# A change to a kernel

A Trainium2 kernel in raw Bass. Each change is traced through the code before it is run; then its result is given, and at the end why.

## The inputs

From the reference program:

~~~python
D_MODEL = 1024
BATCH = 1
SEQ = 256
DEPTH = 1
D_MIX = D_MODEL
ATTN_HEADS = 8
HEAD_DIM = 64
D_ATTN = ATTN_HEADS * HEAD_DIM
CONV_GROUPS = 8
D_CONV = D_MIX - D_ATTN
CONV_WIDTH = 3
IDX_HEADS = 8
IDX_DIM = 64
MAX_TOPK = 256
Q_BLOCK = 128
PEER_HEADS = 8
PEER_KEYS = 128
PEER_EXPERTS = PEER_KEYS * PEER_KEYS
PEER_HALF = 128
PEER_QDIM = 2 * PEER_HALF
PEER_TOPK = 16
EPS = 1e-6
SPLITS = [D_ATTN, D_ATTN, D_ATTN, D_CONV, D_CONV, D_CONV, IDX_HEADS * IDX_DIM, IDX_DIM, IDX_HEADS]
D_IN = sum(SPLITS)
DEPTH_2 = 2
N_Q_HEADS = 8
N_KV_HEADS = 2
ATTN_WIDTH = N_Q_HEADS * HEAD_DIM
KV_WIDTH = N_KV_HEADS * HEAD_DIM
WINDOW = 128
ATTN_BLOCK = 128
GMLP_GROUPS = 4
GMLP_GROUP_DIM = 128
GMLP_WIDTH = GMLP_GROUPS * GMLP_GROUP_DIM
CHUNK = 128
SPLITS_2 = (ATTN_WIDTH, KV_WIDTH, KV_WIDTH, ATTN_WIDTH,
          GMLP_WIDTH, GMLP_WIDTH, GMLP_WIDTH, D_MODEL, D_MODEL)
IN_WIDTH = sum(SPLITS_2)
ALPHA = (2 * DEPTH_2) ** 0.25
BETA = (8 * DEPTH_2) ** -0.25
LN_EPS = 1e-5
def setup_inputs(seed=0):
    out = dict(first_inputs(seed))
    for name, value in second_inputs(seed + 1).items():
        if name != "x":
            out[name + "_2"] = value
    return out
def setup_inputs(seed=0):
    import zlib
    import numpy as np
    out = dict(_drawn_inputs(seed))
    spreads = {}
    factors = {'norm2_w': 3.552,
     'q_norm_w': 8.0,
     'k_norm_w': 8.0,
     'conv_b': 8.0,
     'attn_out_norm_w': 4.049,
     'conv_out_norm_w': 4.512,
     'b_in_2': 8.0,
     'attn_sinks_2': 58.396,
     'gmlp_ln_g_2': 64.0,
     'gmlp_ln_b_2': 64.0,
     'b_spatial_2': 29.177,
     'b_out_2': 3.041}
    for name, (base, spread) in spreads.items():
        noise = np.random.default_rng([zlib.crc32(name.encode()), seed]).standard_normal(out[name].shape)
        drawn = base * np.exp(spread * noise) if base else spread * noise
        out[name] = __import__('jax').numpy.asarray(drawn.astype(out[name].dtype))
    for name, factor in factors.items():
        out[name] = (out[name] * factor).astype(out[name].dtype)
    return out
~~~

## The kernel

This version passes the check below. Parts that the changes do not touch are left out, as marked.

~~~python
from collections import namedtuple
from contextlib import ExitStack
import concourse.bass as bass
from concourse import mybir
ALU = mybir.AluOpType
ACT = mybir.ActivationFunctionType
AX = mybir.AxisListType.X
F32 = mybir.dt.float32
F32R = mybir.dt.float32r
I32 = mybir.dt.int32
U32 = mybir.dt.uint32
P = 128
# ... lines 13 to 15 left out
KC = D // P
# ... lines 17 to 34 left out
PAIRS = SLOTS - LOW_SLOTS
AHEAD = 2
EXPERTS = 4
N1W, N2W, B_ADA, CONV_W, CONV_B, ATT_W, CNV_W, Q_W, K_W, COLS = 0, 8, 16, 64, 76, 80, 84, 88, 89, 90
BQ, BK, BV, BUG, BZG, BZA, LCOLS = 0, 4, 5, 6, 10, 14, 18
GROUP_ROW = 512
def halves(name, n=512, chunks=KC, width=256):
    return [(name, at, min(width, n - at), chunks) for at in range(0, n, width)]
UNITS_1 = halves("iq") + [("idx", 0, 136, KC)]
for name in ("q", "k", "v", "cc", "cx", "cb"):
    UNITS_1 += halves(name)
UNITS_1 += halves("out", D)
MIX_UNITS = len(UNITS_1)
def queries_of(h):
    return ("wq", h * 2 * KEYS, 2 * KEYS, KC)
def keys_of(h):
    return ("sub", h * 2 * KEYS, 4 * KEYS, 1)
for h in range(0, EXPERT_HEADS, 2):
    UNITS_1 += [queries_of(h)] + ([queries_of(1)] if h == 0 else []) + [keys_of(h)] + ([queries_of(h + 1)] if h else [])
def columns_of(name, n):
    return [("columns", name, at, 0) for at in range(0, n, 2 * P)]
def rows_of(name, n, chunks):
    return [("rows", name, at, k) for at in range(0, n, 512) for k in range(0, chunks, 4)]
UNITS_2 = rows_of("vg", 512, KC) + columns_of("q", 512) + columns_of("kv", 2 * P) + columns_of("ug", 512) + columns_of("zg", 512) + \
    columns_of("za", 512) + rows_of("ga", D, KC) + rows_of("gg", D, KC) + rows_of("ba", D, HC) + rows_of("bg", D, HC) + rows_of("out", D, KC)
N1, N2 = len(UNITS_1), len(UNITS_2)
Piece = namedtuple("Piece", "unit column chunks place")
def pieces(units):
    out, place = [], 0
    for n, (name, at, width, chunks) in enumerate(units, BATCH):
        for j in range(width // P):
            out.append(Piece(n, j * P, chunks, place))
# ... lines 67 to 73 stand in the diff
assert len(LO_1) == len(PIECES_1)
def ada_column(n):
    return n if n >= 2 * KC else n // 2 + (KC if n % 2 == 0 else 0)
def raw_turn(n):
    return n - (n > OWN_UNIT)
def raw_unit(turn):
    return turn + (turn >= OWN_UNIT)
def starts(units):
    at = [0]
    for _, _, width, chunks in units:
        at.append(at[-1] + width * chunks)
    return at
AT_1 = starts(UNITS_1)
GROUP = 4
Use = namedtuple("Use", "name pieces tile owner")
def uses_of_layer():
    out, piece = [], 0
    def columns(name, n, owner="a"):
        nonlocal piece
        for _ in range(n):
            out.append(Use(name, (piece, piece + 1), None, owner))
            piece += 2
    def rows(name, n, chunks):
        nonlocal piece
        for _ in range(n):
            out.extend(Use(name, tuple(range(piece, piece + chunks // 2)), t, "d") for t in range(NT))
            piece += chunks // 2
    rows("vg", 1, KC)
    columns("q", 2)
    columns("kv", 1)
    columns("ug", 1)
    out.append(Use("vt", (), None, "a"))
# ... lines 106 to 160 left out
        self.n += 1
        ins.then_inc(self.sem, 1)
    def wait(self, back=0):
        self.eng.wait_ge(self.sem, self.n - back)
    def link(self, ins):
        self.mark(ins)
        self.wait()
def build(nc, a, out):
    ctx = ExitStack()
    with ctx:
        def sb(name, shape, dt=F32):
            return ctx.enter_context(nc.sbuf_tensor(name, shape, dt))
        def sem(name):
            return ctx.enter_context(nc.semaphore(name))
        wring = sb("wring", [P, RING, WUNIT])
        with ExitStack() as rounded_parts:
            whi, wlo = [rounded_parts.enter_context(nc.sbuf_tensor(n, [P, PRING, WPIECE], F32R)) for n in ("whi", "wlo")]
            xh, xl, yh, yl = [rounded_parts.enter_context(nc.sbuf_tensor(n, [P, KC, T], F32R)) for n in ("xh", "xl", "yh", "yl")]
        low_pairs = sb("low_pairs", [P, LOW_SLOTS, 2 * D])
        SPARE_AT = 7936
        with ExitStack() as spare_stack:
            spare_stack.enter_context(nc.sbuf_tensor("to_spare", [P, SPARE_AT], F32))
            spare_parts = spare_stack.enter_context(nc.sbuf_tensor("spare_parts", [P, 4, WPIECE], F32R))
        rows = sb("rows", [P, PAIRS, 2 * D])
        xT = sb("xT", [P, KC, T])
        hT = sb("hT", [P, KC, T])
        work = sb("work", [P, 8192])
        wsT = sb("wsT", [P, LAYERS * 4, P])
        pq = sb("pq", [P, 2, 2, T])
        sink = sb("sink", [P, LAYERS, HEADS])
        cols = sb("cols", [P, COLS])
# ... lines 192 to 197 stand in the diff
        mean = sb("mean", [P, P])
        blk = sb("blk", [P, P])
        rstd = sb("rstd", [P, T])
        smax = sb("smax", [P, NT, HEADS])
        ssum = sb("ssum", [P, NT, HEADS])
        ssink = sb("ssink", [P, NT, HEADS])
        warm = sb("warm", [P, 1])
        qk_root_, inv_q, inv_k = sb("qk_root_", [P, 2, NT * HEADS]), sb("inv_q", [P, NT, HEADS]), sb("inv_k", [P, NT * HEADS])
        inv_k_T, qk_weight = sb("inv_k_T", [P, P]), sb("qk_weight", [P, 1])
        ystat = sb("ystat", [P, NT, 2])
        top8 = sb("top8", [P, NT, 8])
        bn = sb("bn", [P, NT, 6])
        mv = sb("mv", [P, NT, 2])
        bn2 = sb("bn2", [P, NT, 2, 6])
        mv2 = sb("mv2", [P, NT, 2])
        flat = rows[:, :, :].rearrange("p r d -> p (r d)")
        class Area:
            def __init__(self, ap, at=0):
                self.ap, self.at = ap, at
            def take(self, n):
                self.at += n
                assert self.at <= self.ap.shape[1]
                return self.ap[:, self.at - n:self.at]
        r1 = Area(flat)
        ada = r1.take(ADA_RING * D).rearrange("p (s d) -> p s d", s=ADA_RING)
        p_buf = [r1.take(HEADS * P), r1.take(HEADS * T)]
        pt_buf = [r1.take(HEADS * P), r1.take(HEADS * T)]
        cbc = r1.take(D)
        y_place = Area(low_pairs[:, 6:, :].rearrange("p s d -> p (s d)"))
        sq = y_place.take(KC * T).rearrange("p (c t) -> p c t", t=T)
        cc = y_place.take(HC * T).rearrange("p (c t) -> p c t", t=T)
# ... lines 229 to 260 left out
        expert = [w3.take(PICKS).bitcast(I32) for _ in range(EXPERTS)]
        negtop = w3.take(1)
        gate = [w3.take(PICKS) for _ in range(EXPERTS)]
        gate_sum = [w3.take(1) for _ in range(EXPERTS)]
        gate_inv = [w3.take(1) for _ in range(EXPERTS)]
        dots = [w3.take(PICKS) for _ in range(2)]
        act_dots = [w3.take(PICKS) for _ in range(2)]
        weight = [w3.take(PICKS) for _ in range(2)]
        assert w3.at <= 4096
        count16 = sb("count16", [P, PICKS], I32)
# ... lines 271 to 309 left out
        aux = ctx.enter_context(nc.psum_tensor("aux", [P, 6, 512], F32))
        peer_sum = [aux[:, 2 + 2 * t:4 + 2 * t, :].rearrange("p b n -> p (b n)") for t in range(NT)]
        h2_tok = [pj[:, :, :].rearrange("p b n -> p (b n)"), aux[:, 0:2, :].rearrange("p b n -> p (b n)")]
        x_loaded, c_loaded, cols_loaded, par_loaded = sem("x_loaded"), sem("c_loaded"), sem("cols_loaded"), sem("par_loaded")
        w_loaded, own_unit_loaded = [sem(f"w_loaded{s}") for s in range(RING)], sem("own_unit_loaded")
        ada_loaded = [sem(f"ada_loaded{s}") for s in range(ADA_RING)]
        ada_used = sem("ada_used")
        last_ada_loaded, last_ada_used = sem("last_ada_loaded"), sem("last_ada_used")
        pool_chain, dve_chain, act_chain = sem("pool_chain"), sem("dve_chain"), sem("act_chain")
        const_ready = sem("const_ready")
# ... lines 320 to 322 left out
        mod_ready = sem("mod_ready")
# ... lines 324 to 378 left out
        def chunk_out(m, width=T):
            b, j, _, _ = SEATS_1[m]
# ... lines 381 to 384 left out
        def done(units, token_major):
            n, out = 0, []
            for name, at, width, _ in units:
# ... lines 388 to 398 left out
        def bank_free(pe, m):
            b, j, first, _ = SEATS_1[m]
# ... lines 401 to 511 left out
        def _(sp):
            sp.dma_start(xT[:, :, :], a["xT"].rearrange("c p t -> p c t")).then_inc(x_loaded, 16)
            def load_ada(n):
                if n >= ADA_RING:
                    sp.wait_ge(ada_used, n - ADA_RING + 1)
# ... lines 517 to 580 left out
                        was, q = divmod(unit - RING - N1, N2)
                        wait_lo(sp, was, 2 * q)
                        wait_lo(sp, was, 2 * q + 1)
                    s = raw_turn(unit) % RING
                    sp.dma_start(wring[:, s, :], a["w2"][l, n]).then_inc(w_loaded[s], 16)
            for t in range(NT):
                for c in range(2):
                    sp.wait_ge(x_normed, (LAYERS - 1) * 2 * NT + 2 * t + c + 1)
                    sp.dma_start(out[tile_of(t), half(c)], res[:, t, half(c)]).then_inc(stored, 16)
            sp.wait_ge(stored, 16 * 2 * NT)
        @block.gpsimd
        def _(pool):
            chain = Chain(pool, pool_chain)
            pool.memset(eps[:, 0:1], RMS_EPS).then_inc(const_ready, 1)
            pool.memset(eps[:, 1:2], LN_EPS).then_inc(const_ready, 1)
            pool.memset(ones[:, :], 1.0).then_inc(const_ready, 1)
            pool.memset(mean[:, :], 1.0 / D).then_inc(const_ready, 1)
            chain.link(pool.memset(ident[:, :], 0.0))
            pool.affine_select(out=ident[:, :], in_=ident[:, :], compare_op=ALU.not_equal, fill=1.0, base=0,
                               pattern=[[-1, P]], channel_multiplier=1).then_inc(const_ready, 1)
            chain.link(pool.memset(blk[:, :], 1.0))
            pool.affine_select(out=blk[:, 0:DH], in_=blk[:, 0:DH], compare_op=ALU.is_ge, fill=0.0, base=DH - 1,
                               pattern=[[0, DH]], channel_multiplier=-1).then_inc(const_ready, 1)
            pool.affine_select(out=blk[:, DH:], in_=blk[:, DH:], compare_op=ALU.is_ge, fill=0.0, base=-DH,
                               pattern=[[0, DH]], channel_multiplier=1).then_inc(const_ready, 1)
            pool.iota(count16[:, :], pattern=[[1, PICKS]], base=0, channel_multiplier=0).then_inc(const_ready, 1)
            pool.memset(u[:, :, 0:2], 0.0).then_inc(const_ready, 1)
            chain.link(pool.memset(spread, 0.0))
            pool.affine_select(out=spread.rearrange("p (c s d) -> p c s d", s=2, d=DH), in_=spread.rearrange("p (c s d) -> p c s d", s=2, d=DH),
                               compare_op=ALU.not_equal, fill=1.0, base=0, pattern=[[2, NT * HC], [1, 2], [0, DH]],
                               channel_multiplier=-1).then_inc(const_ready, 1)
            for t in range(NT):
# ... lines 613 to 624 stand in the diff
            pool.affine_select(out=wsT[:, :, :], in_=wsT[:, :, :], compare_op=ALU.is_ge, fill=0.0, base=0,
                               pattern=[[0, LAYERS * 4], [1, P]], channel_multiplier=-1).then_inc(const_ready, 1)
            base = 4 + 2 + 4 + 4 + NT
            for c in range(HC):
                pool.wait_ge(taken_act, base + 4 + c + 1)
                pool.tensor_tensor(u[:, c, 2:], u[:, c, 2:], cc[:, c, :], ALU.mult).then_inc(u_ready, 1)
            for g in range(NT * EXPERT_HEADS):
                pool.wait_ge(routed, g + 1)
                for j in range(PICKS):
                    n = g * PICKS + j
                    if n == LAST_ADA_SLOT:
                        pool.wait_ge(last_ada_used, KC)
                    if n >= SLOTS:
                        pool.wait_ge(pair_used, n - SLOTS + 1)
                    pool.indirect_dma_start(
                        out=pair(n), out_offset=None, in_=a["peer_uv"],
                        in_offset=bass.IndirectOffsetOnAxis(ap=expert[g % EXPERTS][:, j:j + 1], axis=0)) \
                        .then_inc(pair_loaded[n % SLOTS], 16)
            pool.iota(distance, pattern=[[-1, T]], base=P, channel_multiplier=1).then_inc(bias_iota, 1)
            pool.wait_ge(bias_lin, HEADS)
            chain.link(pool.affine_select(out=bias8[:, :, :], in_=bias8[:, :, :], compare_op=ALU.is_ge, fill=MASKED,
                                          base=P, pattern=[[0, HEADS], [-1, T]], channel_multiplier=1))
            pool.affine_select(out=bias8[:, :, :], in_=bias8[:, :, :], compare_op=ALU.is_ge, fill=MASKED,
                               base=-1, pattern=[[0, HEADS], [1, T]], channel_multiplier=-1).then_inc(bias_ready, 1)
            for l in range(1, LAYERS):
                pool.wait_ge(late_rows_loaded, 16 * (l + 1))
                pool.wait_ge(x_normed, l * 2 * NT)
                for t in range(NT):
                    pool.wait_ge(x_turned, (l - 1) * 2 * NT + 2 * t + 2)
                    chain.link(pool.tensor_scalar(res[:, t, :], res[:, t, :], ALPHA, None, ALU.mult))
                    pool.tensor_tensor(res[:, t, :], res[:, t, :], out_row, ALU.add).then_inc(residual, 1)
        @block.scalar
        def _(act):
            chain = Chain(act, act_chain)
            act.dma_start(cbc, a["c"].partition_broadcast(P).rearrange("p o d -> p (o d)")).then_inc(c_loaded, 16)
# ... lines 660 to 667 stand in the diff
            act.wait_ge(sums, 1)
            nc.scalar.activation(rstd[:, :], aux[:, 0, 0:T], ACT.Sqrt, bias=eps[:, 0:1], scale=1.0 / D).then_inc(std_ready, 1)
            rounded = [0]
            def round_to(n):
                for k in range(rounded[0], n):
# ... lines 673 to 680 stand in the diff
            round_to(2)
            act.dma_start(wsT[:, :, :], a["wsT"].rearrange("g s t -> s g t")).then_inc(par_loaded, 16)
            act.dma_start(sink[:, :, :].rearrange("p l h -> p (l h)"),
                          a["sink"].partition_broadcast(P).rearrange("p o d -> p (o d)")).then_inc(par_loaded, 16)
            act.dma_start(lcol[:, :, :], a["lcol"]).then_inc(par_loaded, 16)
            taken = [0]
            def take(dst, width=T, sq_to=None):
                m = taken[0]
                taken[0] += 1
                chunk_wait(act, m)
                if sq_to is not None:
                    nc.scalar.activation(sq_to, chunk_out(m, width), ACT.Square).then_inc(qk_sq, 1)
                nc.scalar.copy(dst, chunk_out(m, width)).then_inc(taken_act, 1)
            for c in range(4):
                take(iqT[:, c, :])
            take(ikT)
            take(iw[:, :, :].rearrange("p n h -> p (n h)"), width=NT * HEADS)
            round_to(3)
            for b in range(6):
                act.wait_ge(idx_raw, b + 1)
                dst = relu[0][:, b * 512:(b + 1) * 512] if b < 2 else relu[1][:, (b - 2) * 512:(b - 1) * 512]
                nc.scalar.activation(dst, aux[:, b, :], ACT.Relu).then_inc(idx_relu, 1)
            round_to(4)
            for c in range(4):
                take(qn[:, c, :], sq_to=sq[:, c, :])
                if c % 2:
                    round_to(c + 5)
            for c in range(4):
                take(kn[:, c, :], sq_to=sq[:, 4 + c, :])
                if c % 2:
                    round_to(c + 9)
            def qk_root(n):
                act.wait_ge(qk_sum, n + 1)
                nc.scalar.activation(qk_root_[:, n, :], aux[:, n, 0:NT * HEADS], ACT.Sqrt, bias=eps[:, 0:1], scale=1.0 / DH).then_inc(qk_std, 1)
# ... lines 715 to 726 left out
            def exps(s, buf, t, l=None, scale=None):
                act.wait_ge(s["negmax"], at(l, NT, t + 1))
                for h in range(HEADS):
                    nc.scalar.activation(probs(buf, t, h), probs(buf, t, h), ACT.Exp, bias=smax[:, t, h:h + 1],
# ... lines 731 to 754 left out
            for t in range(NT):
                act.wait_ge(att1["y_sq"], t + 1)
                nc.scalar.activation(ystat[:, t, 1:2], ystat[:, t, 0:1], ACT.Sqrt, bias=eps[:, 0:1], scale=1.0 / 512) \
                    .then_inc(att1["y_std"], 1)
            act.wait_ge(conv_sum, 1)
            nc.scalar.activation(rstd[:, :], aux[:, 4, 0:T], ACT.Sqrt, bias=eps[:, 0:1], scale=1.0 / 512).then_inc(conv_std, 1)
            for t in range(NT):
                ts = slice(t * P, (t + 1) * P)
                act.wait_ge(att1["y_turned"], t + 1)
                for c in range(HC):
                    nc.scalar.activation(yaT[:, c, ts], aux[:, 2 + t, c * P:(c + 1) * P], ACT.Copy,
                                         scale=cols[:, ATT_W + c:ATT_W + c + 1]).then_inc(att1["y_done"], 1)
# ... lines 767 to 781 left out
            for t, ts in enumerate(halves_):
                act.wait_ge(sums, 2 + t)
                nc.scalar.activation(rstd[:, ts], aux[:, 2 + t, 0:P], ACT.Sqrt, bias=eps[:, 0:1], scale=1.0 / D).then_inc(std_ready, 1)
            def shift(t):
                for c in range(KC):
                    act.wait_ge(h_scaled, (1 + t) * KC + c + 1)
                    h = hT[:, c, halves_[t]]
                    nc.scalar.activation(h, h, ACT.Identity, bias=mod[:, 3 * KC + c:3 * KC + c + 1]).then_inc(h_ready, 1)
# ... lines 790 to 808 left out
            def gate_exps(g):
                act.wait_ge(routed, g + 1)
                nc.scalar.activation(gate[g % EXPERTS], top, ACT.Exp, bias=negtop, accum_out=gate_sum[g % EXPERTS]).then_inc(gate_exp, 1)
# ... lines 812 to 820 left out
            for g in range(NT * EXPERT_HEADS):
                for k, (first, size) in enumerate(groups_of(g)):
# ... lines 823 to 826 left out
                    for j in range(first, first + size):
                        if g:
                            act.wait_ge(pair_used, (g - 1) * PICKS + j + 1)
                        nc.scalar.activation(diag[:, j, :], ident[:, :], ACT.Copy, scale=weight[g % 2][:, j:j + 1]).then_inc(diag_ready, 1)
# ... lines 831 to 847 left out
            for l in range(LAYERS):
                def col(n):
                    return lcol[:, l, n:n + 1]
                def take_pair(u, dst, func, bias):
                    wait_filled(act, l, u)
                    nc.scalar.activation(dst[0], bank(u)[:, 0:T], func, bias=col(bias[0]))
                    nc.scalar.activation(dst[1], bank(u)[:, T:], func, bias=col(bias[1])).then_inc(emptied["a"], 1)
                def take_columns(name, i, dst, func, bias):
                    take_pair(use(name, i), [dst[:, 2 * i + j, :] for j in range(2)], func, [bias + 2 * i + j for j in range(2)])
# ... lines 857 to 870 left out
                take_columns("q", 0, qT, ACT.Identity, BQ)
                layer_hi(act, l, 8, 9)
                take_columns("q", 1, qT, ACT.Identity, BQ)
                layer_hi(act, l, 10, 11)
                take_pair(use("kv"), [kT, vT], ACT.Identity, [BK, BV])
# ... lines 876 to 896 left out
                for t in range(NT):
                    act.wait_ge(vn_stat, l * NT + (t + 1))
                    nc.scalar.activation(mv[:, t, 1:2], mv[:, t, 1:2], ACT.Sqrt, bias=eps[:, 1:2]).then_inc(vn_std, 1)
# ... lines 900 to 926 left out
                for t in range(NT):
                    act.wait_ge(ln_stat, l * NT + t + 1)
                    nc.scalar.activation(mv2[:, t, 1:2], mv2[:, t, 1:2], ACT.Sqrt, bias=eps[:, 1:2]).then_inc(ln_std, 1)
# ... lines 930 to 936 left out
        def _(pe):
            mm = nc.tensor.matmul
# ... lines 939 to 946 left out
            def by_parts(o, w, x, start=True, stop=True):
                mm(o, w[0], x[0], start=start, stop=False)
                mm(o, w[0], x[1], start=False, stop=False)
                return mm(o, w[1], x[0], start=False, stop=stop)
            def input_parts(ready, count):
                seen = set()
                def chunk_parts(k):
                    if k not in seen:
                        pe.wait_ge(ready, count(k))
                        seen.add(k)
                    return xh[:, k, :], xl[:, k, :]
                return chunk_parts
            def whole(x, n, between=None, done=1):
                for _ in range(n):
                    hi, lo = parts(next_pieces(1))
                    chunks = hi.shape[1]
                    m = chunk[0]
                    chunk[0] += 1
                    bank_free(pe, m)
                    for k in range(chunks):
                        ins = by_parts(chunk_out(m), (hi[:, k, :], lo[:, k, :]), x(k), k == 0, k == chunks - 1)
                        if between:
                            between(k)
                    ins.then_inc(proj, done)
            def token_major(x):
                m = chunk[0]
                chunk[0] += NT
                for half_ in range(2):
                    w = part_pairs(next_pieces(2))
                    for t in range(NT):
                        if half_ == 0:
                            bank_free(pe, m + t)
                        o = chunk_out(m + t, 512)[:, half_ * 256:half_ * 256 + 256]
                        for k in range(KC):
                            ins = by_parts(o.rearrange("p (s n) -> p s n", s=2), [z[:, tile_of(t)] for z in x(k)], w(k),
                                           k == 0, k == KC - 1)
                        if half_ == 1:
                            ins.then_inc(proj, 1)
            def keep_busy(n, b):
                pe.wait_ge(const_ready, 13)
# ... lines 987 to 992 stand in the diff
            ins.then_inc(sums, 1)
            h_in = input_parts(h_split, lambda k: k + 1)
            def warm_up(n):
                for _ in range(n):
                    mm(aux[:, 1, 0:T], ident[:, :], xT[:, 0, :], start=True, stop=True)
            def first_products(k, n):
                pe.wait_ge(h_ready, k + 1)
                w_wait(pe, n)
                w, m = w_slot(n), 2 * n
                for j in range(1 if n == 2 else 2):
                    ins = mm(chunk_out(m + j), w[:, k, j * P:(j + 1) * P], hT[:, k, :], start=(k == 0 and j == 0), stop=(k == KC - 1),
                             skip_group_check=True)
                    if k == KC - 1 and n < 2:
                        ins.then_inc(proj, 1)
                if n == 2:
                    for t in range(NT):
                        ins = mm(chunk_out(m + 1)[:, t * HEADS:(t + 1) * HEADS], hT[:, k, tile_of(t)], w[:, k, P:P + HEADS], start=False, stop=(k == KC - 1),
# ... lines 1010 to 1022 stand in the diff
                for n in range(BATCH):
                    first_products(k, n)
            chunk[0] = BATCH_PIECES + 1
            whole(h_in, 1)
            pe.wait_ge(taken_act, 6)
            for t in range(NT):
                for h in range(HEADS):
                    r = slice(64 * (h // 4), 64 * (h // 4) + 64)
                    ins = mm(logit_bank(t, h), iqT[r, h % 4, t * P:(t + 1) * P], ikT[r, 0:(t + 1) * P], start=True, stop=True)
                    if h % (4 >> t) == (4 >> t) - 1:
                        ins.then_inc(idx_raw, 1)
            whole(h_in, 3)
            whole(h_in, 4)
            def qk_sums(n):
                pe.wait_ge(qk_sq, 4 * n + 4)
                pe.wait_ge(idx_relu, n + 1)
                for t in range(NT):
                    for c in range(HC):
                        m = HEADS * t + 2 * c
                        ins = mm(aux[:, n, m:m + 2], sq[:, 4 * n + c, tile_of(t)], blk[:, ::DH], start=True, stop=True)
                ins.then_inc(qk_sum, 1)
            qk_sums(0)
            token_major(h_in)
            qk_sums(1)
            whole(h_in, 2)
            pe.wait_ge(qk_inv, 1)
            pe.wait_ge(idx_relu, 6)
            nc.tensor.transpose(aux[0:NT * HEADS, 2, 0:P], inv_k[:, :], ident[:, :]).then_inc(inv_k_turned, 1)
            whole(h_in, 1)
            pe.wait_ge(inv_k_out, 1)
            pe.wait_ge(const_ready, 12)
            for c in range(HC):
                for t in range(NT):
                    ins = mm(aux[:, 3 + c // 2, (c % 2) * T + t * P:(c % 2) * T + (t + 1) * P], spread[:, (t * HC + c) * P:(t * HC + c + 1) * P],
# ... lines 1057 to 1059 left out
            def logits(s, q, k, l=None):
                for t in range(NT):
                    for h in range(HEADS):
                        ins = mm(logit_bank(t, h), q(h, t), k(h, (t + 1) * P), start=True, stop=True)
                        if h % (4 >> t) == (4 >> t) - 1:
                            ins.then_inc(s["logits"], 1)
            def turn_p(s, buf, l=None):
                for t in range(NT):
                    pe.wait_ge(s["probs"], at(l, NT * HEADS, (t + 1) * HEADS))
                    for k in range(t + 1):
                        for h in range(HEADS):
                            b = 2 * t + 2 * k + h // 4
                            ins = nc.tensor.transpose(aux[:, b, (h % 4) * P:(h % 4 + 1) * P], probs(buf, t, h)[:, k * P:(k + 1) * P], ident[:, :])
                            if h % 4 == 3:
                                ins.then_inc(s["p_turned"], 1)
            def sum_v(s, buf, v, l=None):
                for t in range(NT):
                    pe.wait_ge(s["p_out"], at(l, 6, 2 if t == 0 else 6))
                    for h in range(HEADS):
                        for k in range(t + 1):
                            ins = mm(aux[:, t, h * DH:(h + 1) * DH], probs_T(buf, t, k)[:, h, :], v(h, k), start=(k == 0), stop=(k == t))
                    ins.then_inc(s["summed"], 1)
            def turn_y(s, y, l=None):
                for t in range(NT):
                    pe.wait_ge(s["y_ready"], at(l, NT, t + 1))
                    for c in range(HC):
                        ins = nc.tensor.transpose(aux[:, 2 + t, c * P:(c + 1) * P], y[:, t, c * P:(c + 1) * P], ident[:, :])
# ... lines 1087 to 1094 left out
            for c in range(HC):
                pe.wait_ge(conv_sq, c + 1)
                ins = mm(aux[:, 4, 0:T], ones[:, :], sq[:, c, :], start=(c == 0), stop=(c == HC - 1))
# ... lines 1098 to 1101 left out
            for c in range(0, KC + 2, 2):
                if c < KC:
                    whole(mixed_in, 2)
                for k in range(max(c - 2, 0), c):
                    for t in range(NT):
                        pe.wait_ge(squares, KC + k + 1 if k < KC - 1 else 2 * KC + t)
                        ins = mm(aux[:, 2 + t, 0:P], ones[:, :], sq[:, k, t * P:(t + 1) * P], start=(k == 0), stop=(k == KC - 1))
                        if k == KC - 1:
                            ins.then_inc(sums, 1)
            def turn_h2(t):
                for c in range(KC):
                    ins = nc.tensor.transpose(h2_tok[t][:, c * P:(c + 1) * P], hT[:, c, t * P:(t + 1) * P], ident[:, :])
                ins.then_inc(h2_turned, 1)
            def score_query(h):
# ... lines 1116 to 1119 left out
                for s in range(2):
                    if h:
                        pe.wait_ge(queries_out, 2 * h + s - 1)
                    for k in range(KC):
                        ins = mm(aux[:, 4 + s, ts], w[:, k, s * P:(s + 1) * P], hT[:, k, ts], start=(k == 0), stop=(k == KC - 1))
                    ins.then_inc(queries, 1)
            def score_keys(h):
# ... lines 1127 to 1132 left out
                for t in range(1 if h == 0 else 0, NT):
                    for s in range(2):
                        ins = mm(aux[:, h % 2, (2 * t + s) * KEYS:(2 * t + s + 1) * KEYS], pq[:, h % 2, s, t * P:(t + 1) * P],
                                 w[:, 0, (2 * (h % 2) + s) * KEYS:(2 * (h % 2) + s + 1) * KEYS], start=True, stop=True)
                ins.then_inc(expert_scores, 1)
            def sum_pair(t, n):
                pe.wait_ge(diag_ready, n + 1)
                for c in range(KC):
                    ins = mm(peer_sum[t][:, c * P:(c + 1) * P], pair(n)[:, D + c * P:D + (c + 1) * P], diag[:, n % PICKS, :],
                             start=(n % (EXPERT_HEADS * PICKS) == 0 and c % 4 == 0), stop=False, skip_group_check=True)
                ins.then_inc(pair_used, 1)
            def early_scores_of_head_0():
                w_wait(pe, UNITS_1.index(queries_of(0)))
                w = w_slot(UNITS_1.index(queries_of(0)))
                for s in range(2):
                    for k in range(KC):
                        if s == 0:
                            pe.wait_ge(h_ready, KC + k + 1)
                        ins = mm(aux[:, 4 + s, 0:P], w[:, k, s * P:(s + 1) * P], hT[:, k, 0:P], start=(k == 0), stop=(k == KC - 1))
# ... lines 1152 to 1154 left out
                for s in range(2):
                    pe.wait_ge(early_query_out, s + 1)
                    ins = mm(aux[:, 0, s * KEYS:(s + 1) * KEYS], pq[:, 0, s, 0:P], w_slot(n)[:, 0, s * KEYS:(s + 1) * KEYS], start=True, stop=True)
# ... lines 1158 to 1162 left out
            def rows_pass(l, u, hi, lo, ready, at_=None, last_piece_behind=None):
                ts, last = tile_of(USES[u].tile), 2 * len(USES[u].pieces) - 1
                for i, p in enumerate(USES[u].pieces):
# ... lines 1166 to 1173 left out
                    for j in range(2):
# ... lines 1175 to 1177 left out
                        mm(bank(u), hi[:, k, ts], w_hi_[:, j, :], start=(k == 0), stop=False)
                        mm(bank(u), lo[:, k, ts], w_hi_[:, j, :], start=False, stop=False)
                        ins = mm(bank(u), hi[:, k, ts], w_lo_[:, j, :], start=False, stop=(k == last))
# ... lines 1181 to 1206 left out
            pe.wait_ge(const_ready, 13)
            for l in range(LAYERS):
# ... lines 1209 to 1228 left out
                def turn_quarter(src, t, c, b):
                    for q in range(4):
                        ins = nc.tensor.transpose(aux[:, b, q * P:(q + 1) * P], src[:, t, (4 * c + q) * P:(4 * c + q + 1) * P], ident[:, :])
# ... lines 1232 to 1246 left out
                if l == 0:
                    for t in range(NT):
                        for c in range(2):
                            for q in range(4):
                                ins = nc.tensor.transpose(aux[:, 2 * t + c, q * P:(q + 1) * P], xT[:, 4 * c + q, tile_of(t)], ident[:, :])
# ... lines 1252 to 1256 left out
                for t in range(NT):
                    ins = nc.tensor.transpose(bank(use("vt"))[:, tile_of(t)], vT[:, tile_of(t)], ident[:, :])
# ... lines 1259 to 1272 left out
                for t in range(NT):
                    pe.wait_ge(vn_ready, l * NT + (t + 1))
                    for g in range(4):
                        ins = mm(aux[:, 4 + t, g * P:(g + 1) * P], vg[:, t, g * P:(g + 1) * P], wsT[:, l * 4 + g, :], start=True, stop=True)
# ... lines 1277 to 1298 left out
        def _(dve):
            v = nc.vector
            chain = Chain(dve, dve_chain)
            def ada_dots(lo, hi):
                for n in range(lo, hi):
                    dve.wait_ge(ada_loaded[n % ADA_RING], 16 * (n // ADA_RING + 1))
                    tile = ada[:, n % ADA_RING, :]
                    v.tensor_tensor_reduce(tile, tile, cbc, 1.0, 0.0, ALU.mult, ALU.add,
                                           mod[:, ada_column(n):ada_column(n) + 1]).then_inc(ada_used, 1)
            def ada_bias(lo, hi):
                dve.wait_ge(ada_used, hi)
                chain.link(v.tensor_tensor(mod[:, lo:hi], mod[:, lo:hi], cols[:, B_ADA + lo:B_ADA + hi], ALU.add))
            def last_ada_tiles():
                dve.wait_ge(last_ada_loaded, 16)
                for c in range(KC):
                    tile = last_ada[:, c, :]
                    v.tensor_tensor_reduce(tile, tile, cbc, 1.0, 0.0, ALU.mult, ALU.add,
                                           mod[:, LAST_ADA + c:LAST_ADA + c + 1]).then_inc(last_ada_used, 1)
                dve.wait_ge(last_ada_used, KC)
                chain.link(v.tensor_tensor(mod[:, LAST_ADA:], mod[:, LAST_ADA:], cols[:, B_ADA + LAST_ADA:B_ADA + 6 * KC], ALU.add))
            def part(n):
                return mod[:, n * KC:(n + 1) * KC]
            def second_gain():
                chain.link(v.tensor_scalar(gain[:, :], part(4), 1.0, None, ALU.add))
                chain.link(v.tensor_tensor(gain[:, :], gain[:, :], cols[:, N2W:N2W + KC], ALU.mult))
            def second_norm():
                for t in range(NT):
                    ts = slice(t * P, (t + 1) * P)
                    dve.wait_ge(std_ready, 2 + t)
                    chain.link(v.reciprocal(rstd[:, ts], rstd[:, ts]))
                    for c in range(KC):
                        v.scalar_tensor_tensor(hT[:, c, ts], xT[:, c, ts], gain[:, c:c + 1], rstd[:, ts], ALU.mult, ALU.mult).then_inc(h_scaled, 1)
            dve.wait_ge(c_silu, 1)
            dve.wait_ge(cols_loaded, 16)
            lowered = [0]
            def low_to(n):
                for k in range(lowered[0], n):
                    split_lo(dve, "d", k)
                lowered[0] = n
            def h_low(c):
                dve.wait_ge(h_rounded, c + 1)
                v.tensor_tensor(xl[:, c, :], hT[:, c, :], full(xh[:, c, :]), ALU.subtract).then_inc(h_split, 1)
            dve.wait_ge(const_ready, 3)
            def first_dots(c):
                ada_dots(2 * c, 2 * c + 2)
            def scale_h(lo, hi):
                for c in range(lo, hi):
                    v.scalar_tensor_tensor(hT[:, c, :], xT[:, c, :], cols[:, N1W + c:N1W + c + 1], rstd[:, :], ALU.mult, ALU.mult).then_inc(h_scaled, 1)
            first_dots(0)
# ... lines 1348 to 1357 stand in the diff
            low_to(2)
            ada_dots(2 * KC, 2 * KC + ADA_RING)
            dve.wait_ge(taken_act, 6)
            dve.wait_ge(const_ready, 12)
            for h in range(HEADS):
                for t in range(NT):
                    dve.wait_ge(idx_relu, 2 * t + h // (4 >> t) + 1)
                    w, r = iw[:, t, head1(h):head1(h) + 1], probs(relu, t, h)
                    if h == 0:
                        chain.mark(v.tensor_scalar(score[t], r, w, None, ALU.mult))
                    else:
                        chain.wait(back=1)
                        chain.mark(v.scalar_tensor_tensor(score[t], r, w, score[t], ALU.mult, ALU.add))
            for t in range(NT):
                chain.wait(back=1)
                chain.mark(v.scalar_tensor_tensor(score[t], score[t], IDX_SCALE, keep[t], ALU.mult, ALU.add))
            for n in range(TOPK // 8):
                for t in range(NT):
                    chain.wait(back=1)
                    chain.mark(v.max(top8[:, t, :], score[t] if n == 0 else left[t]))
                for t in range(NT):
                    chain.wait(back=1)
                    chain.mark(v.match_replace(left[t], top8[:, t, :], score[t] if n == 0 else left[t], LOW))
            for t in range(NT):
                chain.wait(back=1)
                chain.mark(v.tensor_tensor(keep[t], score[t], left[t], ALU.is_gt))
            for t in range(NT):
                chain.wait(back=1 - t)
                v.tensor_scalar(keep[t], keep[t], 1.0, -MASKED, ALU.subtract, ALU.mult).then_inc(keep_ready, 1)
            def by_head(z):
                return z.rearrange("p (t c s) -> p t s c", c=HC, s=2)
            dve.wait_ge(qk_std, 2)
# ... lines 1390 to 1393 left out
            chain.mark(v.tensor_tensor(qk_weight[:, :], cols[:, Q_W:Q_W + 1], cols[:, K_W:K_W + 1], ALU.mult))
# ... lines 1395 to 1401 left out
            def mask_logits(s, buf, bias, t, l=None, scale=ATT_SCALE):
                for h in range(HEADS):
                    dve.wait_ge(s["logits"], at(l, 6, 2 * t + h // (4 >> t) + 1))
                    chain.mark(v.tensor_tensor_reduce(probs(buf, t, h), logit_bank(t, h), bias(t, h), scale, LOW,
                                                      ALU.add, ALU.max, smax[:, t, h:h + 1]))
# ... lines 1407 to 1422 left out
            for c in range(HC):
                dve.wait_ge(u_ready, c + 1)
                chain.mark(v.tensor_scalar(cc[:, c, :], u[:, c, 2:T + 2], cols[:, CONV_W + 2 * HC + c:CONV_W + 2 * HC + c + 1],
                                           cols[:, CONV_B + c:CONV_B + c + 1], ALU.mult, ALU.add))
            for tap in (1, 0):
                for c in range(HC):
                    chain.wait(back=HC - 1)
                    chain.mark(v.scalar_tensor_tensor(cc[:, c, :], u[:, c, tap:T + tap], cols[:, CONV_W + tap * HC + c:CONV_W + tap * HC + c + 1],
                                                      cc[:, c, :], ALU.mult, ALU.add))
# ... lines 1432 to 1437 left out
            for t in range(NT):
                dve.wait_ge(att1["probs"], (t + 1) * HEADS)
                chain.link(over_sums(att1, ytok, t))
                v.tensor_tensor_reduce(p_buf[t][:, 0:512], ytok[:, t, :], ytok[:, t, :], 1.0, 0.0, ALU.mult, ALU.add,
# ... lines 1442 to 1450 left out
            for c in range(HC):
                v.scalar_tensor_tensor(cc[:, c, :], cc[:, c, :], cols[:, CNV_W + c:CNV_W + c + 1], rstd[:, :], ALU.mult, ALU.mult) \
# ... lines 1453 to 1462 left out
            for c in range(KC):
# ... lines 1464 to 1467 left out
                if c < KC - 1:
                    v.scalar_tensor_tensor(xT[:, c, :], chunk_out(m), mod[:, 2 * KC + c:2 * KC + c + 1], xT[:, c, :], ALU.mult, ALU.add) \
# ... lines 1470 to 1476 left out
                else:
                    for t in range(NT):
                        ts = slice(t * P, (t + 1) * P)
                        v.scalar_tensor_tensor(xT[:, c, ts], chunk_out(m)[:, ts], mod[:, 2 * KC + c:2 * KC + c + 1], xT[:, c, ts], ALU.mult, ALU.add) \
# ... lines 1481 to 1506 left out
            def route_pairs(g):
                chain.link(v.tensor_tensor(combo.rearrange("p (k n) -> p k n", n=PICKS),
                                           half_top[:, 0, :].unsqueeze(2).broadcast_to([P, PICKS, PICKS]),
                                           half_top[:, 1, :].unsqueeze(1).broadcast_to([P, PICKS, PICKS]), ALU.add))
# ... lines 1511 to 1514 left out
            def route_experts(g):
# ... lines 1516 to 1521 left out
                chain.link(v.tensor_reduce(flat2(picked), rows_, AX, ALU.add))
                if g >= EXPERTS:
                    dve.wait_ge(pair_used, (g - EXPERTS + 1) * PICKS)
                v.scalar_tensor_tensor(expert[g % EXPERTS], picked[:, 0, :], float(KEYS), picked[:, 1, :], ALU.mult, ALU.add).then_inc(routed, 1)
# ... lines 1526 to 1529 left out
            def dot(g, j):
# ... lines 1531 to 1533 left out
                v.tensor_tensor_reduce(row, row, h2_tok[g // EXPERT_HEADS], 1.0, 0.0, ALU.mult, ALU.add,
# ... lines 1535 to 1544 left out
            def join(t):
                for c in range(KC):
                    x = xT[:, c, t * P:(t + 1) * P]
                    v.scalar_tensor_tensor(x, peer_sum[t][:, c * P:(c + 1) * P], mod[:, 5 * KC + c:5 * KC + c + 1], x, ALU.mult, ALU.add) \
# ... lines 1549 to 1589 left out
            for l in range(LAYERS):
                def vg_add(t):
                    wait_filled(dve, l, use("vg", t))
                    dve.wait_ge(vg_rows_loaded, 16)
                    v.tensor_tensor(vg[:, t, :], bank(use("vg", t)), vg_rows[:, l, :], ALU.add).then_inc(emptied["d"], 1)
                def gate_add(name, c, t):
# ... lines 1596 to 1598 left out
                    v.tensor_tensor(z[:, t, half(c)], bank(u), row[:, half(c)], ALU.add).then_inc(emptied["d"], 1)
# ... lines 1600 to 1605 left out
                def merge(c, t):
                    branch("bg", c, t)
                    wait_emptied(dve, l, use("bg", 2 * c + t))
                    v.tensor_tensor(sga[:, t, half(c)], sga[:, t, half(c)], sgg[:, t, half(c)], ALU.add).then_inc(gated, 1)
# ... lines 1610 to 1612 left out
                def add_out(c, t):
# ... lines 1614 to 1620 left out
                    v.tensor_tensor(z, bank(u), z, ALU.add).then_inc(emptied["d"], 1)
                    wait_emptied(dve, l, u)
                    chain.mark(v.bn_stats(bn2[:, t, c, :], z))
                def layer_norm(t):
# ... lines 1625 to 1629 left out
                    for c in range(2):
# ... lines 1631 to 1633 left out
                        v.scalar_tensor_tensor(z, z, mv2[:, t, 1:2], norm_rows[:, D + c * 512:D + (c + 1) * 512], ALU.mult, ALU.add).then_inc(x_normed, 1)
# ... lines 1635 to 1650 left out
                if l == 0:
                    dve.wait_ge(late_rows_loaded, 16)
                    for t in range(NT):
                        for c in range(2):
                            dve.wait_ge(x0_turned, 2 * t + c + 1)
                            v.scalar_tensor_tensor(res[:, t, half(c)], aux[:, 2 * t + c, :], ALPHA, out_row[:, half(c)], ALU.mult, ALU.add) \
# ... lines 1657 to 1659 left out
                for t in range(NT):
# ... lines 1661 to 1665 left out
                    v.tensor_tensor(ssink[:, t, :], smax[:, t, :], sk, ALU.add).then_inc(att2["sink_in"], 1)
# ... lines 1667 to 1669 left out
                for j in range(2):
                    ins = v.tensor_scalar(ug[:, 2 + j, :], bank(use("ug", 1))[:, j * T:(j + 1) * T], lcol[:, l, BUG + 2 + j:BUG + 3 + j], None, ALU.add)
# ... lines 1672 to 1674 left out
                for t in range(NT):
# ... lines 1676 to 1679 left out
                    v.scalar_tensor_tensor(z, z, mv[:, t, 1:2], lnv_b, ALU.mult, ALU.add).then_inc(vn_ready, 1)
                for t in range(NT):
                    dve.wait_ge(att2["sink_exp"], l * NT + (t + 1))
                    chain.link(v.tensor_tensor(ssum[:, t, :], ssum[:, t, :], ssink[:, t, :], ALU.add))
# ... lines 1684 to 1697 left out
                for t in range(NT):
                    dve.wait_ge(mixed, l * NT + (t + 1))
                    chain.mark(v.tensor_tensor(zg[:, :, tile_of(t)], by_chunk(aux[:, 4 + t, :]), by_chunk(brow[:, l, :]), ALU.add))
# ... lines 1701 to 1747 left out
def kernel(**inputs):
# ... lines 1749 to 1777 left out
    arrays = {
# ... lines 1779 to 1786 left out
        "cols": np.concatenate([col(x["norm1_w"]), col(x["norm2_w"]), col(x["b_ada"]), col(x["conv_w"].reshape(-1)), col(x["conv_b"]),
# ... lines 1788 to 1810 left out
~~~

## The check

Each version is built for the chip and then run in the instruction-level simulator with its race detector on. The run must end, and the outputs must be finite and agree with the reference within bounds. A version can fail by a data race, a semaphore race, a deadlock, NaN or inf, wrong values, a read of memory that it has not written, or a refusal by the build. The simulator fills memory that was never written with NaN and refuses most reads of bytes that still belong to an earlier tile.

## Change 1, to the kernel above

~~~diff
--- before.py
+++ after.py
@@ -67,7 +67,7 @@
             place += 1
     return out
 BATCH, BATCH_PIECES, OWN_UNIT = 3, 5, 4
-WARM = (5, 2, 2)
+WARM = (12, 5, 2, 2)
 ADA_AFTER = {4: range(16, 21), 7: (21, 22), 8: (23, 24), 9: (25, ), 13: range(26, 29), 18: range(29, 40)}
 PIECES_1 = pieces(UNITS_1[BATCH:MIX_UNITS])
 LO_1 = "d" * 2 + "p" * 14 + "d" * 16
@@ -192,6 +192,7 @@
         lcol = sb("lcol", [P, LAYERS, LCOLS])
         mod = sb("mod", [P, 48])
         gain = sb("gain", [P, KC])
+        scale_bias = sb("scale_bias", [P, KC])
         eps = sb("eps", [P, 2])
         ident = sb("ident", [P, P])
         ones = sb("ones", [P, P])
@@ -613,12 +614,6 @@
                 chain.link(pool.memset(keep[t], 0.0))
                 pool.affine_select(out=keep[t], in_=keep[t], compare_op=ALU.is_ge, fill=LOW, base=t * P,
                                    pattern=[[-1, (t + 1) * P]], channel_multiplier=1).then_inc(const_ready, 1)
-            pool.wait_ge(cols_loaded, 16)
-            for c in range(KC):
-                pool.wait_ge(ada_used, 2 * c + 2)
-                pool.tensor_scalar(gain[:, c:c + 1], mod[:, KC + c:KC + c + 1], cols[:, B_ADA + KC + c:B_ADA + KC + c + 1], 1.0,
-                                   ALU.add, ALU.add).then_inc(mod_ready, 1)
-                pool.tensor_tensor(mod[:, c:c + 1], mod[:, c:c + 1], cols[:, B_ADA + c:B_ADA + c + 1], ALU.add).then_inc(mod_ready, 1)
             for n in range(2, LO_1.rindex("p") + 1):
                 split_lo(pool, "p", n)
             pool.wait_ge(par_loaded, 48)
@@ -660,8 +655,10 @@
             act.dma_start(cols[:, :], a["cols"]).then_inc(cols_loaded, 16)
             act.wait_ge(c_loaded, 16)
             nc.scalar.activation(cbc, cbc, ACT.Silu).then_inc(c_silu, 1)
-            act.wait_ge(const_ready, 2)
+            act.wait_ge(const_ready, 3)
+            nc.scalar.activation(scale_bias[:, :], cols[:, B_ADA + KC:B_ADA + 2 * KC], ACT.Identity, bias=ones[:, 0:1]).then_inc(mod_ready, 1)
             nc.scalar.activation(warm[:, :], eps[:, 0:1], ACT.Sqrt)
+            act.wait_ge(mod_ready, 1)
             act.wait_ge(x_loaded, 16)
             for c in range(KC):
                 nc.scalar.activation(sq[:, c, :], xT[:, c, :], ACT.Square).then_inc(squares, 1)
@@ -673,8 +670,11 @@
                     split_hi(act, k)
                 rounded[0] = n
             for c in range(KC):
+                act.wait_ge(ada_used, 2 * c + 2)
+                nc.scalar.activation(gain[:, c:c + 1], mod[:, KC + c:KC + c + 1], ACT.Identity, bias=scale_bias[:, c:c + 1]).then_inc(mod_ready, 1)
+                nc.scalar.activation(mod[:, c:c + 1], mod[:, c:c + 1], ACT.Identity, bias=cols[:, B_ADA + c:B_ADA + c + 1]).then_inc(mod_ready, 1)
                 act.wait_ge(h_scaled, c + 1)
-                act.wait_ge(mod_ready, 2 * c + 2)
+                act.wait_ge(mod_ready, 2 * c + 3)
                 nc.scalar.activation(hT[:, c, :], hT[:, c, :], ACT.Identity, bias=mod[:, c:c + 1], scale=gain[:, c:c + 1]).then_inc(h_ready, 1)
                 act.wait_ge(h_ready, c + 1)
                 nc.scalar.copy(xh[:, c, :], hT[:, c, :]).then_inc(h_rounded, 1)
@@ -987,6 +987,8 @@
                 for _ in range(n):
                     mm(aux[:, b, 0:2 * P], ident[:, :], wsT[:, 0:2, :].rearrange("p g t -> p (g t)"), start=True, stop=True)
             pe.wait_ge(const_ready, 7)
+            for _ in range(WARM[0]):
+                mm(aux[:, 1, 0:P], ident[:, :], blk[:, :], start=True, stop=True)
             for c in range(KC):
                 pe.wait_ge(squares, c + 1)
                 ins = mm(aux[:, 0, 0:T], ones[:, :], sq[:, c, :], start=(c == 0), stop=(c == KC - 1))
@@ -1010,13 +1012,13 @@
                                  skip_group_check=True)
                     if k == KC - 1:
                         ins.then_inc(proj, 2)
-            warm_up(WARM[0])
+            warm_up(WARM[1])
             first_products(0, 0)
             first_products(0, 1)
-            warm_up(WARM[1])
+            warm_up(WARM[2])
             first_products(1, 0)
             first_products(1, 1)
-            warm_up(WARM[2])
+            warm_up(WARM[3])
             first_products(0, 2)
             first_products(1, 2)
             for k in range(2, KC):
@@ -1348,10 +1350,12 @@
             dve.wait_ge(std_ready, 1)
             chain.link(v.reciprocal(rstd[:, :], rstd[:, :]))
             dve.wait_ge(x_loaded, 16)
-            scale_h(0, 4)
+            scale_h(0, 2)
             first_dots(1)
-            scale_h(4, KC)
-            for c in range(2, KC):
+            scale_h(2, 5)
+            first_dots(2)
+            scale_h(5, KC)
+            for c in range(3, KC):
                 first_dots(c)
             for c in range(KC):
                 h_low(c)
~~~

### Trace

**Step 1. The diff, hunk by hunk.**
- `WARM` goes from three entries to four.
- A new SBUF tensor `scale_bias` [P, 8] in fp32 takes 32 bytes per partition.
- Pool loses `wait_ge(cols_loaded, 16)`, eight waits on `ada_used`, and the sixteen small operations that wrote `gain` and `mod[:, 0:8]` and incremented `mod_ready`.
- The Activation prologue waits for `const_ready` 3 instead of 2, writes `scale_bias` from `cols` with bias `ones[:, 0:1]` (`mod_ready` +1), and later waits for `mod_ready` 1.
- In the Activation per-chunk loop, `gain` and `mod` are now written here after `ada_used` 2c+2, and the wait becomes `mod_ready` 2c+3.
- PE issues 12 extra matmuls into `aux[:, 1, 0:P]` from `ident` and `blk`.
- The `warm_up` calls move to indices 1, 2 and 3.
- DVE interleaves `scale_h` and `first_dots` differently.

**Step 2. `WARM`.** `WARM[0]` = 12 feeds the new loop. `WARM[1..3]` = 5, 2, 2 feed the three calls that used 5, 2, 2 before. All printed uses are renumbered, and the counts of the old warm-ups are unchanged.

**Step 3. Operands of the new activations.** ScalarE computes func(scale·in + bias), and the Trainium skill's ScalarE page allows a [128,1] pointer operand for bias. `ones[:, 0:1]`, `scale_bias[:, c:c+1]` and `cols[:, B_ADA+c:...]` are such columns in SBUF. `cols[:, 24:32]` lies within `COLS` = 90 columns and matches the width of `scale_bias`. The arithmetic is gain = mod + (b_ada + 1), the old sum with another association. These forms are legal and the values agree.

**Step 4. Who fills each operand of the first new activation?** The new line is `activation(scale_bias[:, :], cols[:, B_ADA + KC:B_ADA + 2 * KC], ACT.Identity, bias=ones[:, 0:1])`.

`ones` is the third `const_ready` increment on Pool, after the two `eps` memsets, so the wait for 3 covers it.

`cols` is filled by `act.dma_start(cols[:, :], a["cols"]).then_inc(cols_loaded, 16)`, two instructions before the Silu. Does anything make Activation wait for that transfer? The whole prologue is printed:
1. the `cbc` transfer, incrementing `c_loaded`;
2. the `cols` transfer, incrementing `cols_loaded`;
3. `wait_ge(c_loaded, 16)`;
4. Silu on `cbc`;
5. `wait_ge(const_ready, 3)`;
6. the new read of `cols`.

No wait on `cols_loaded` appears.

**Step 5. Could another wait imply it?** `c_loaded` at 16 shows only that the earlier transfer landed. The `cols` transfer is later on the same queue, and the DMA page of the Trainium skill says that transfers through one engine are not ordered and that the completion semaphore is the ordering available. The issuing engine does not wait for its own transfer.

`const_ready` 3 comes from Pool memsets that precede any Pool wait on `cols_loaded`. The Silu touches only `cbc`. So no path leads from `cols_loaded` to this read.

In the old code Pool's `wait_ge(cols_loaded, 16)` stood ahead of the `cols` reads, and Activation reached the result through `mod_ready`. The block was removed with its wait, and its role for this read was not taken over. The write of `cols` and the read of `cols[:, 24:32]` are unordered.

**Step 6. Does the second `cols` read have the same gap?** In the loop, `mod[:, c]` is biased by `cols[:, B_ADA + c]` after `act.wait_ge(ada_used, 2 * c + 2)`. DVE runs `wait_ge(c_silu, 1)` and `wait_ge(cols_loaded, 16)` before its first `ada_dots`, so any `ada_used` increment comes after `cols` landed. For c = 0 (2), c = 3 (8) and c = 7 (16) the read is ordered. The gap is confined to the `scale_bias` line.

**Step 7. Counts of `mod_ready`.** Increments are 1 for `scale_bias`, then two per chunk. After chunk 0 the count is 3, after chunk 3 it is 9, after chunk 7 it is 17. The waits 2c+3 give 3, 9, 17. Every increment is on Activation, so a wait cannot be met by another engine's increment. `act.wait_ge(mod_ready, 1)` also orders `scale_bias` before its first use as a bias. Other users of `mod_ready` would stand in unprinted lines.

**Step 8. `gain` and `mod` hazards.** `mod[:, c]` and `mod[:, KC + c]` are written by DVE's reductions. `ada_column(2c)` is KC + c and `ada_column(2c+1)` is c, so `ada_used` 2c+2 covers both. The in-place biasing of `mod[:, c]` is followed by the 2c+3 wait before `hT` uses it. These pairs are closed.

**Step 9. Can DVE and Activation block each other?** DVE runs `first_dots(0)`, waits for `std_ready` 1, then `scale_h(0,2)`, `first_dots(1)`, `scale_h(2,5)`, `first_dots(2)`, `scale_h(5,8)`, and dots 3 to 7. `std_ready` is issued by Activation before its chunk loop, and depends on `sums` from PE and on the squares, not on `ada_used`. Chunk 0 needs `ada_used` 2 and `h_scaled` 1; chunk 2 needs 6 and 3; chunk 7 needs 16 and 8. DVE needs nothing from that loop before `h_low`. Neither engine waits in a circle.

**Step 10. The new PE matmuls.** `const_ready` 7 counts two `eps`, `ones`, `mean`, `ident` and two halves of `blk`, so `ident` and `blk` are complete. They write bank 1 with start and stop set, while the norm sum goes to bank 0. The later `warm_up` also overwrites bank 1 on the same engine. No other engine reads bank 1 this early in the printed lines.

**Step 11. Pool after the removal.** The waits gone are `cols_loaded` and `ada_used` 2 to 16. The next work is `split_lo` for n from 2, whose own waits are not printed, then `wait_ge(par_loaded, 48)` before `wsT`. The printed Pool lines read no `cols` afterwards.

**Step 12. Weighing.** The certain fault is the unordered read of `cols` in the `scale_bias` line. It holds on every schedule as a missing order, at almost the first work of Activation. Whether stale data is read on a chip depends on timing, since the `cbc` wait and the Silu over 1024 columns may give the transfer time to land; the race detector does not need a bad value. The forecast is a data race on `cols`, with NaN or an unwritten read as the less likely first report.

Verdict before the run: it fails with a data race (chance of passing: 4 in 100).

### Result

The version failed with a data race.

~~~text
RaceCondition: Single-core race (core 0)
READ(cols) without proper synchronization with prior op WRITE(cols) that updates cols_loaded to 16, but this READ only waited on cols_loaded >= 0. The prior op is SDMA packets on HWDGE queue of Activation (qActDynamicHW) engines 0,1,2,3,4,5,6,7,8,9,10,11,12,13,14,15 (#1 on engine 0).
Prior Instruction I-1489 : ACT DMACopy out=[dt.float32@cols_set:[[90, 128], [1, 90]]] in=[dt.float32@in_cols_set:[[90, 128], [1, 90]]] queue=qActDynamicHW mode=Copy oob_is_err=True cce_op=AluOpType.bypass single_packet=False ant_dge_precooked=True  update:S[cols_loaded]+=16
Current Instruction I-1493 : ACT Activation wait:S[const_ready]>=3 out=[dt.float32@scale_bias_set:[[8, 128], [1, 8]]] in=[dt.float32@cols_set+24:[[90, 128], [1, 8]], dt.float32@ones_set:[[128, 128], [1, 1]], 1, 0] func=ActivationFunctionType.Identity  update:S[mod_ready]++1
~~~

## Trying a fix

Steps 4 and 5 found this fault: I-1493, the `scale_bias` activation, reads `cols` from column 24 behind `const_ready` 3 only, while I-1489 raises `cols_loaded` to 16. The repair supplies that wait on Activation, directly before the read.

~~~diff
--- before.py
+++ after.py
@@ -657,4 +657,5 @@
             nc.scalar.activation(cbc, cbc, ACT.Silu).then_inc(c_silu, 1)
             act.wait_ge(const_ready, 3)
+            act.wait_ge(cols_loaded, 16)
             nc.scalar.activation(scale_bias[:, :], cols[:, B_ADA + KC:B_ADA + 2 * KC], ACT.Identity, bias=ones[:, 0:1]).then_inc(mod_ready, 1)
             nc.scalar.activation(warm[:, :], eps[:, 0:1], ACT.Sqrt)
~~~

The wait for `cols_loaded` 16 is the full increment of the only printed transfer into `cols`, issued earlier by Activation itself, so it orders the read and cannot block. It also covers the chunk loop's later reads of `cols`. No count or space changes. The remaining risk is a second fault hidden by this early stop, such as an unprinted user of `mod_ready` or of `cols` that relied on Pool's removed waits. Chance of passing: 80 in 100.

The patched version passed the check.

The run confirms that the wait for `cols_loaded` 16 clears the race and that no second fault that the check reports hid behind it; the patched version was not run on a chip. The patch cures the fault and keeps the whole change. It gives up one possible overlap: the warming `Sqrt` and the squares on Activation now come after the `cols` transfer has landed. Speed was not timed.

## Why change 1 failed

The deciding rule stands in the DMA page of the Trainium skill: two DMAs on one queue are not ordered, and only the full completion count shows that the data has landed. In the kernel before the change, Pool read the same 8 columns behind its own `pool.wait_ge(cols_loaded, 16)`. A chip could be harmed too: an early read would give a wrong `scale_bias` and so a wrong `gain` (not run).

The trace in hindsight. The forecast was right, and by the real cause. Steps 4 and 5 decided it, and step 6 confines the gap correctly: DVE waits on `cols_loaded` before its first dots, so `ada_used` covers the later read. The counts recount: `mod_ready` 3, 9, 17; `ada_used` 2, 8, 16; seven `const_ready` increments up to `blk`. Steps 7 and 11 rested partly on unprinted lines, as step 7 said of other users of `mod_ready` and step 11 of the waits in `split_lo`. The patched version differs from the failing one by the wait alone, so the check accepted the rest of the change with it, including the 12 matmuls and the new DVE order.

To carry over. When work moves from one engine to another, list the waits removed with it and check that each DMA-filled operand still has a wait on its completion semaphore, or on something that follows from it, even on the engine that issued the DMA.
